# A change to a kernel

A Trainium2 kernel in raw Bass. Each change is traced through the code before it is run; then its result is given, and at the end why.

## The inputs

From the reference program:

~~~python
D_MODEL = 1024
BATCH = 1
SEQ = 512
DEPTH = 2
GRID_W = 64
CTX_LEN = 256
EPS = 1e-6
ADA_CHUNKS = 6
MLA_HEADS = 4
MLA_NOPE = 64
MLA_ROPE = 32
MLA_QK = MLA_NOPE + MLA_ROPE
MLA_V = 64
MLA_Q_LORA = 192
MLA_KV_LORA = 128
ROPE_THETA = 10000.0
Q_BLOCK = 128
GDN_HEADS = 4
GDN_DK = 128
GDN_DV = 128
GDN_CONV = 3
GDN_CHUNK = 64
POOL_WINDOWS = (2, 4, 8, 16)
POOL_GROUP = 64
POOL_WIDTH = POOL_GROUP * len(POOL_WINDOWS)
D_MIX = MLA_HEADS * MLA_V + GDN_HEADS * GDN_DV + POOL_WIDTH
N_EXPERTS = 16
EC_CAPACITY_FACTOR = 2
D_EXPERT = 512
IN_SPLITS = (MLA_Q_LORA, MLA_KV_LORA, MLA_ROPE,
             GDN_HEADS * GDN_DK, GDN_HEADS * GDN_DK, GDN_HEADS * GDN_DV, GDN_HEADS * GDN_DV,
             2 * GDN_HEADS, 2 * GDN_HEADS, POOL_WIDTH)
IN_COLS = sum(IN_SPLITS)
kernel_name = "hybrid_mla_gdn_pool_ecmoe_dit"
~~~

The reference program's inputs, by name, type and shape:

~~~text
x: float32 [1, 512, 1024]
c: float32 [1, 1024]
ctx: float32 [1, 256, 1024]
c_ctx: float32 [1024]
ada_w: float32 [2, 1024, 6144]
ada_b: float32 [2, 6144]
norm1_g: float32 [2, 1024]
norm2_g: float32 [2, 1024]
w_in: float32 [2, 1024, 2672]
mla_q_a_norm: float32 [2, 192]
mla_w_uq: float32 [2, 192, 384]
mla_kv_a_norm: float32 [2, 128]
mla_w_ukv: float32 [2, 128, 512]
mla_q_norm: float32 [2, 96]
mla_k_norm: float32 [2, 96]
gdn_conv_w: float32 [2, 3, 1536]
gdn_a_log: float32 [2, 2, 4]
gdn_dt_bias: float32 [2, 2, 4]
gdn_norm_g: float32 [2, 128]
pool_w: float32 [2, 4, 64, 64]
pool_scale: float32 [2, 256]
w_out: float32 [2, 1024, 1024]
moe_router: float32 [2, 1024, 16]
moe_w_gate: float32 [2, 16, 1024, 512]
moe_w_up: float32 [2, 16, 1024, 512]
moe_w_down: float32 [2, 16, 512, 1024]
~~~

## The kernel

This version passes the check below. Parts that the changes do not touch are left out, as marked.

~~~python
from contextlib import ExitStack
import numpy as np
import concourse.bass as bass
from concourse import mybir
F32 = mybir.dt.float32
ALU = mybir.AluOpType
ACT = mybir.ActivationFunctionType
AX = mybir.AxisListType
P = 128
D = 1024
KD = D // P
CTX = 256
SEQ = 512
T = CTX + SEQ
NT = T // P
CT = CTX // P
DEPTH = 2
EPS = 1e-6
GRID_W = 64
ROPE_THETA = 10000.0
H = 4
NOPE, ROPE, DV = 64, 32, 64
QK = NOPE + ROPE
Q_LORA, KV_LORA = 192, 128
GH = 4
WINDOWS = (2, 4, 8, 16)
PG = 64
PAD = 8
N_EXP = 16
F_EXP = 512
FK = F_EXP // P
CAP_L = 2 * SEQ // N_EXP
CAP_C = 2 * CTX // N_EXP
CAP = CAP_L + CAP_C
CTX_ROW = 32
PAIRS = N_EXP // 2
LEVELS = 7
HALF = P // 2
LENT = 4
FIRST_CHUNK = 8
SPARE = (2, 3)
LOG_EXP, SILU, SQRT = "natural_log_exp_and_others", "silu_and_others", "sqrt_and_others"
FIRST_MOE_SLOT = 4
WARM_SUM, WARM_NORM, WARM_TOP, WARM_GATHER = (8, 3), 4, (7, 17), (9, 5)
OUT_REST, OUT_GDN = (0, 1, 6, 7), (2, 3, 4, 5)
# ... lines 46 to 53 stand in the diff
ADA_ALL = [(l, g) for l in range(DEPTH) for g in range(ADA_LOADS)]
ADA_CHUNK = 6
ADA_LATE = ADA_FIRST + ADA_CHUNK * T // P
SPLITS = (Q_LORA, KV_LORA, ROPE, 512, 512, 512, 512, 8, 8, 256)
OFF = [int(x) for x in np.cumsum((0,) + SPLITS)]
SLOTS = 6
COL_DMAS = 10
PAR_DMAS = 13
CONST_DMAS = 4
SLOT_COLS = 256
BANKS = 8
KAB = ROPE + 16
SEGS = ((0, CTX), (CTX, SEQ))
COL_ADA, COL_N1, COL_N2, COL_CONV, COL_KV, COL_GN, COL_Q, COL_PS = 0, 48, 56, 64, 100, 101, 102, 104
N_COLS = 106
IN_LOADS = [("pool", OFF[9], OFF[10]), ("qlkv", 0, SLOT_COLS), ("kvr", SLOT_COLS, OFF[3])]
IN_LOADS += [("qkv%d" % j, OFF[3] + 256 * j, OFF[3] + 256 * (j + 1)) for j in range(6)]
IN_LOADS += [("z%d" % j, OFF[6] + 256 * j, OFF[6] + 256 * (j + 1)) for j in range(2)]
def shape_constants():
    s = np.arange(P)
    out = {"k_ident": np.eye(P, dtype=np.float32)}
    out["k_tri"] = np.stack([s[:, None] <= s[None, :], s[:, None] >= s[None, :]], 1).astype(np.float32)
    lev = np.zeros((P, 2, LEVELS, HALF), np.float32)
    half = HALF * (s // HALF)[:, None] + np.arange(HALF)[None, :]
    for n in range(LEVELS - 1):
        b = 1 << n
        same = (s[:, None] // (2 * b)) == (half // (2 * b))
        low_row, low_col = (s[:, None] // b) % 2 == 0, (half // b) % 2 == 0
        lev[:, 0, n] = same & ~low_row & low_col
        lev[:, 1, n] = same & low_row & ~low_col
    lev[:, :, LEVELS - 1] = (s[:, None] == half)[:, None, :]
    out["k_lev"] = lev
    slots = np.tile(np.arange(CAP_L, dtype=np.float32), (P, 1))
    tokens = s[:, None] + P * np.arange(SEQ // P)[None, :]
    groups = np.concatenate([s[:, None] % 32 == np.arange(32)[None, :], s[:, None] % 8 == np.arange(8)[None, :]], 1)
    out["k_iota"] = np.concatenate([slots, tokens.astype(np.float32), groups.astype(np.float32)], 1)
    n = ROPE // 4
    inv = np.float32(ROPE_THETA) ** (-np.arange(n, dtype=np.float32) / np.float32(n))
    t = np.arange(SEQ)
    ar = (t // GRID_W).astype(np.float32)[:, None] * inv
    ac = (t % GRID_W).astype(np.float32)[:, None] * inv
    cos = np.concatenate([np.cos(ar), np.cos(ar), np.cos(ac), np.cos(ac)], 1)
    sin = np.concatenate([-np.sin(ar), np.sin(ar), -np.sin(ac), np.sin(ac)], 1)
    tab = np.stack([cos, sin], 1).astype(np.float32)
    out["k_rope"] = np.ascontiguousarray(tab.reshape(SEQ // P, P, 2, ROPE).transpose(1, 0, 2, 3))
    pool = np.zeros((P, 2, 17), np.float32)
    for g, w in enumerate(WINDOWS):
        rows, c = slice(64 * (g % 2), 64 * (g % 2) + 64), g // 2
        for j in range(8):
            pool[rows, c, j] = w / (w - max(0, w // 2 - j))
            pool[rows, c, 8 + j] = w / (w - max(0, w // 2 - (8 - j)))
        pool[rows, c, 16] = 1.0 / w
    out["k_pool"] = pool
    return out
def build_program(nc, A, out):
    ctx = ExitStack()
    with ctx:
        def sb(name, shape):
            return ctx.enter_context(nc.sbuf_tensor(name, shape, F32))
        def sem(name):
            return ctx.enter_context(nc.semaphore(name))
        xT = sb("xT", [P, KD, T])
        hT = sb("hT", [P, KD, T])
        ring = sb("ring", [P, SLOTS, KD * SLOT_COLS])
        big = sb("big", [P, 12 * T])
        sz = sb("sz", [P, 4 * T])
        dT = sb("dT", [P, 2, T])
        arena = sb("arena", [P, 12 * T])
        ident = sb("ident", [P, P])
        ones = sb("ones", [P, P])
        tri = sb("tri", [P, 2, P])
        lev = sb("lev", [P, 2, LEVELS, HALF])
        wbuf = sb("wbuf", [P, 2 * GH * HALF])
        iota = sb("iota", [P, CAP_L + SEQ // P + 40])
        sum_of_32 = iota[:, CAP_L + SEQ // P:CAP_L + SEQ // P + 32]
        sum_of_8 = iota[0:32, CAP_L + SEQ // P + 32:]
        rope = sb("rope", [P, SEQ // P, 2, ROPE])
        poolc = sb("poolc", [P, 2, 17])
        pstage = sb("pstage", [P, P])
        cstage = arena[0:16, 11 * T:11 * T + P]
# ... lines 134 to 183 left out
        qkvT = at(big, 0, (12, T))
# ... lines 185 to 195 left out
        gQG = [[at(arena, (2 + 2 * q + d) * G1, (GH, P)) for d in range(2)] for q in range(2)]
# ... lines 197 to 201 left out
        gK = [at(arena, (14 + d) * G1, (GH, P)) for d in range(2)]
# ... lines 203 to 287 left out
        NAMES = ["zero", "pcol", "par", "mods1", "mods2", "rinv", "sq1", "sqd1", "hx1", "h1", "sq2", "sqd2", "hx2", "h2", "upad", "pool", "sqm",
                 "abw", "abraw", "abexp", "abln", "gbd", "row1", "rowr", "rowa", "row2", "nm", "rden", "cv1", "qkv", "lsq",
                 "lmul", "xg", "dex", "eb", "dm", "x0", "xd", "away", "ml", "qg", "osq", "mixd", "rmax",
# ... lines 291 to 314 left out
        def product_ready(eng, key, i=None):
            b, n, per = where[key]
            eng.wait_ge(bank_full[b], plus(n + 1, per, i))
            return psum[:, b, :]
# ... lines 319 to 336 left out
        def between(j, slot):
            out = []
            for what, d in BETWEEN[slot]:
                i = j + {"v": -1, "go": -1, "st": -1, "kr": 0, "ks": 0}.get(what, 1)
# ... lines 341 to 343 left out
        def row_products(l, j):
            return sum(2 + (2 if l == 0 or n >= CT else 0) for n in range(1, j))
        def tile_of(d, j):
            return j if d == 0 else (CT - 1 - j if j < CT else NT + CT - 1 - j)
# ... lines 348 to 368 left out
        def _(pe):
# ... lines 370 to 487 left out
            for l in range(DEPTH):
# ... lines 489 to 671 left out
                def gdn_piece(what, j, d):
                    i = tile_of(d, j)
# ... lines 674 to 679 left out
                    elif what == "kk":
                        heads(("kk", l, j, d), lambda o, h: pe.matmul(
                            o, lhsT=qkvT[:, GH + h, t], rhs=qkvT[:, GH + h, t], start=True, stop=True))
                    elif what == "qk" and use_o:
                        heads(("qk", l, j, d), lambda o, h: pe.matmul(
                            o, lhsT=qkvT[:, GH + h, t], rhs=qkvT[:, h, t], start=True, stop=True))
                    elif what == "kr":
                        if j == 0 and d == 0:
                            pe.wait_ge(s["qkv"], sum(len(qkv_segs(m)) for m in range(12)))
                        heads(("kr", l, j, d), lambda o, h: pe.transpose(o, qkvT[:, GH + h, t], ident[:, :]))
                    elif what == "ks":
                        if j:
                            evacuated(pe, ("st", l, j - 1, d))
                            pe.wait_ge(s["qg"], row_products(l, j) + d + 1)
                        b = claim(("ks", l, j, d))
                        for h in range(GH):
                            o = b[:, h * P:(h + 1) * P]
                            m = pe.matmul(o, lhsT=qkvT[:, 2 * GH + h, t], rhs=ident[:, :], is_transpose=True, start=True,
                                          stop=j == 0)
                            if j:
                                m = pe.matmul(o, lhsT=gK[d][:, h, :], rhs=minus_S[:, d, h, :], start=False, stop=True)
                        done(m, ("ks", l, j, d))
                    elif what == "v":
                        evacuated(pe, ("ks", l, j, d))
# ... lines 704 to 708 left out
                    elif what == "go" and use_o:
                        b = claim(("go", l, j, d))
                        if j:
                            pe.wait_ge(s["qg"], row_products(l, j) + 2 + d + 1)
                        evacuated(pe, ("v", l, j, d))
                        evacuated(pe, ("qk", l, j, d))
                        for h in range(GH):
                            o = b[:, h * P:(h + 1) * P]
                            if j:
                                pe.matmul(o, lhsT=minus_S[:, d, h, :], rhs=gQG[j % 2][d][:, h, :], start=True, stop=False)
                            m = pe.matmul(o, lhsT=gV[d][:, h, :], rhs=gE[j % 2][d][:, h, :], start=j == 0, stop=True)
                        done(m, ("go", l, j, d))
                    elif what == "st" and j < NT - 1:
                        evacuated(pe, ("v", l, j, d))
                        evacuated(pe, ("kr", l, j, d))
                        heads(("st", l, j, d), lambda o, h: pe.matmul(
                            o, lhsT=gKD[d][:, h, :], rhs=gV[d][:, h, :], start=True, stop=True))
                def gdn_between(j, slot):
                    for what, i, d in between(j, slot):
                        gdn_piece(what, i, d)
                    if j == 0 and slot in (1, 2):
                        gdn_piece("qk", 0, slot - 1)
# ... lines 731 to 786 left out
                def first_chunk(n):
# ... lines 788 to 796 left out
                    if n in (4, 5):
                        pe.wait_ge(s["lmul"], 2 * GH)
                        gdn_piece("kk", 0, n - 4)
# ... lines 800 to 889 left out
                def out_part(n, ks):
# ... lines 891 to 896 left out
                    for k in ks:
# ... lines 898 to 906 left out
                    if n % 2 and ks[-1] == OUT_GDN[-1]:
# ... lines 908 to 912 left out
                units = [(n, ks) for n in range(early) for ks in (OUT_REST[0:2], OUT_REST[2:4])]
# ... lines 914 to 974 left out
                def pair(claim_, done_, weights_, free_, here, i, nxt):
                    def by_rows(n, names):
                        banks, ws = [], []
                        for half in range(2):
                            w = [weights_(n + 2 * half + e, KD) for e in range(2)]
                            ws.append(w)
                            ks = range(half * KD // 2, (half + 1) * KD // 2)
                            for q in range(2):
# ... lines 983 to 985 left out
                                for k in ks:
                                    for e in range(2):
                                        m = pe.matmul(b[e * CAP_L:(e + 1) * CAP_L, 0:2 * P], lhsT=xs[:, k, e, 0:CAP_L],
                                                      rhs=w[e][:, 2 * (k - ks[0]) + q, :],
# ... lines 990 to 1162 left out
        def _(sp):
# ... lines 1164 to 1176 left out
            def spare_back(n, l):
                if slot_of[n] == SPARE[l] and n in range(spare_next[l], spare_next[l] + LENT):
                    for d in range(2):
                        evacuated(sp, ("kk", l, 0, d))
# ... lines 1181 to 1269 left out
        def _(act):
# ... lines 1271 to 1369 left out
            for l in range(DEPTH):
# ... lines 1371 to 1419 left out
                def middle_tap(m, gs=None):
                    for g in gs or qkv_segs(m):
# ... lines 1422 to 1424 left out
                        act.activation(qkvT[:, m, t0:t0 + w], b[:, 0:w], ACT.Copy, scale=cols[:, cc:cc + 1]
                                       ).then_inc(s["cv1"], 1)
                def silu(m):
# ... lines 1428 to 1430 left out
                    act.activation(qkvT[:, m, t0:T], qkvT[:, m, t0:T], ACT.Silu).then_inc(s["qkv"], len(qkv_segs(m)))
# ... lines 1432 to 1453 left out
                def lsquare(c):
# ... lines 1455 to 1458 left out
                    act.activation(l2b[:, c % 2, t0:T], qkvT[:, c, t0:T], ACT.Square).then_inc(s["lsq"], 1)
# ... lines 1460 to 1481 left out
                def gdn_piece(what, j, d):
                    if what == "g":
# ... lines 1484 to 1491 left out
                        if j:
                            q = gQG[j % 2][d].rearrange("p h c -> p (h c)")
                            act.activation(q, q, ACT.Exp)
                        act.wait_ge(s["away"], 2 * j + d + 1)
                        act.activation(e, e, ACT.Exp, scale=-1.0).then_inc(s["dex"], 1)
                def decay_rows(j, d):
                    if j >= 2 and (need_ctx or tile_of(d, j - 2) >= CT):
                        product_ready(act, ("go", l, j - 2, d))
                    elif j >= 2:
                        act.wait_ge(s["dex"], 2 * (j - 2) + d + 1)
                    act.dma_start(gQG[j % 2][d], gD[l][d, tile_of(d, j)].rearrange("h c -> (h c)").partition_broadcast(P)
# ... lines 1503 to 1665 left out
        def _(dve):
# ... lines 1667 to 1671 left out
            def norm(l, which, ks=range(KD)):
# ... lines 1673 to 1676 left out
                for k in ks:
# ... lines 1678 to 1709 left out
            for l in range(DEPTH):
# ... lines 1711 to 1805 left out
                def outer_taps(m, gs=None):
                    for g in gs or qkv_segs(m):
# ... lines 1808 to 1811 left out
                        a = qkvT[:, m, t0 + 1:t0 + n]
                        link(dve.scalar_tensor_tensor(out=a, in0=b[:, 0:n - 1], scalar=cols[:, COL_CONV + m:
                                                      COL_CONV + m + 1], in1=a, op0=ALU.mult, op1=ALU.add), l)
                        a = qkvT[:, m, t0:t0 + n - 1]
# ... lines 1816 to 1837 left out
                for m in range(8, 12):
                    outer_taps(m)
                    for c in (2 * m - 16, 2 * m - 15):
                        dve.wait_ge(s["rinv"], 2 + c)
                        t0 = SEGS[qkv_segs(c)[0]][0]
                        dve.tensor_tensor(qkvT[:, c, t0:T], qkvT[:, c, t0:T], l2b[:, c % 2, t0:T], ALU.mult
# ... lines 1844 to 1867 left out
                def gdn_piece(what, j, d):
                    i = tile_of(d, j)
                    use_o = need_ctx or i >= CT
                    key = (what, l, j, d)
                    if what == "g":
                        if j == 0:
                            b = product_ready(dve, key).rearrange("p (h c) -> p h c", h=GH)
                        else:
                            dve.wait_ge(s["gr%d" % d], 16 * j)
                            b = gQG[j % 2][d]
# ... lines 1878 to 1889 left out
                    elif what == "kk":
# ... lines 1891 to 1902 left out
                    elif what == "qk" and use_o:
# ... lines 1904 to 1908 left out
                    elif what == "kr":
                        b = product_ready(dve, key).rearrange("p (h c) -> p h c", h=GH)
                        dve.wait_ge(s["dex"], 2 * j + d + 1)
# ... lines 1912 to 1915 left out
                    elif what == "ks":
# ... lines 1917 to 1922 left out
                    elif what == "go" and use_o:
                        b = product_ready(dve, key).rearrange("p (h c) -> p h c", h=GH)
                        o = mixT[:, 2:2 + GH, i * P:(i + 1) * P]
                        first = [tile_of(1 - d, x) for x in range(NT)].index(i) > j
# ... lines 1927 to 1939 left out
                def gdn_between(j, slot):
                    for what, i, d in between(j, slot):
                        gdn_piece(what, i, d)
                    if j == 0 and slot in (1, 2):
                        gdn_piece("qk", 0, slot - 1)
# ... lines 1945 to 1952 left out
                def first_chunk(n):
# ... lines 1954 to 1965 left out
                    if n in (4, 5):
                        gdn_piece("kk", 0, n - 4)
# ... lines 1968 to 2155 left out
        def _(pool):
# ... lines 2157 to 2187 left out
            for l in range(DEPTH):
# ... lines 2189 to 2234 left out
                                   zeros.unsqueeze(1).to_broadcast([P, SEQ // P, D])).then_inc(s["scat"], 16)
                pool.wait_ge(s["par"], 16 * PAR_DMAS)
                jobs, units = row_jobs(l)
                for n, (kind, i) in enumerate(jobs):
                    pool.wait_ge(s["rowa"], n + 1)
                    r = rows[:, n % 2, :, :]
                    w = rown[:, 0 if kind == "k" else 1, :].unsqueeze(1).to_broadcast([P, H, QK])
                    m = pool.tensor_tensor(r, r, w, ALU.mult)
                    if i >= CT:
                        link(m, l)
                        x = r[:, :, NOPE:QK]
                        link(pool.tensor_tensor(rot1, x, rope[:, i - CT, 0, :].unsqueeze(1).to_broadcast(
                            [P, H, ROPE]), ALU.mult), l)
                        x4 = x.rearrange("p h (g a e) -> p h g a e", g=2, a=2)
                        s4 = rope[:, i - CT, 1, :].rearrange("p (g a e) -> p g a e", g=2, a=2)
                        for a in range(2):
                            link(pool.tensor_tensor(rot2[:, :, :, a, :], x4[:, :, :, 1 - a, :],
                                                    s4[:, :, a, :].unsqueeze(1).to_broadcast([P, H, 2, ROPE // 4]),
                                                    ALU.mult), l)
                        m = pool.tensor_tensor(x, rot1, rot2.rearrange("p h g a e -> p h (g a e)"), ALU.add)
                    m.then_inc(s["row2"], 1)
                pool.wait_ge(s["gbd"], 1)
                pool.wait_ge(s["lmul"], 2 * GH)
                product_ready(pool, ("gc", l))
                gX, gXC, gAO = lent_views(l)
                rows_of = [slice(r * HALF, (r + 1) * HALF) for r in range(2)]
                j_out = 0 if need_ctx else CT
                def decays(j):
                    for d in range(2):
                        pool.wait_ge(s["dex"], 2 * j + d + 1)
                        if j:
                            evacuated(pool, ("kk", l, j - 1, d))
                        i = tile_of(d, j)
                        pool.tensor_tensor(gEB[d] if j else gEB0[l][d], gE[j % 2][d] if j else gE0[l][d],
                                           gb[:, 1, i, d * GH:(d + 1) * GH].unsqueeze(2)
                                           .to_broadcast([P, GH, P]), ALU.mult).then_inc(s["eb"], 1)
                    if j:
                        one_sided(j)
                def one_sided(j):
                    for d in range(2):
                        if need_ctx or tile_of(d, j) >= CT:
                            pool.wait_ge(s["eb"], 2 * j + d + 1)
                            pool.tensor_tensor(gE[j % 2][d], gE[j % 2][d] if j else gE0[l][d],
                                               tri[:, d, :].unsqueeze(1).to_broadcast([P, GH, P]), ALU.mult
                                               ).then_inc(s["dm"], 1)
                def masked(n, j):
                    a = gA if j else gA0
                    first = a[:, :, 0:2, :] if n == 0 else a[:, :, GH:GH + 2, :]
                    second = a[:, :, 2:8:5, :] if n == 0 or n % 2 else a[:, :, 2:4, :]
                    mask = lev[:, :, n, :].unsqueeze(2).to_broadcast([P, 2, 2, HALF])
                    pool.tensor_tensor(gML[n % 2][:, :, 0:2, :], first, mask, ALU.mult)
                    pool.tensor_tensor(gML[n % 2][:, :, 2:4, :], second, mask, ALU.mult).then_inc(s["ml"], 1)
                def mask_read(j, n):
                    product_ready(pool, ("zo", l, j, n))
                    product_ready(pool, ("zd", l, j, n))
                def begin(j):
                    for d in range(2):
                        evacuated(pool, ("kk", l, j, d))
                    if j:
                        mask_read(j - 1, 4)
                    masked(0, j)
                    pool.wait_ge(s["ml"], (LEVELS - 1) * j + 1)
                    if j >= 2:
                        product_ready(pool, ("u6", l, j - 2))
                    pool.tensor_tensor(gXC[j % 2][:, :, XB[0]:XB[0] + GH, :], eye.unsqueeze(1).unsqueeze(1).to_broadcast(
                        [P, 2, GH, HALF]), gML[0], ALU.subtract).then_inc(s["x0"], 1)
                    if j:
                        mask_read(j - 1, 5)
                    masked(1, j)
                def third_mask(j):
                    product_ready(pool, ("t0o", l, j))
                    product_ready(pool, ("t0d", l, j))
                    pool.wait_ge(s["x0"], j + 1)
                    masked(2, j)
                def decay_state(j):
                    for d in range(2):
                        if need_ctx or tile_of(d, j) >= CT:
                            product_ready(pool, ("go", l, j, d))
                        else:
                            product_ready(pool, ("v", l, j, d))
# ... lines 2315 to 2329 stand in the diff
                        if need_ctx or i >= CT:
                            pool.tensor_tensor(gQG[j % 2][d], gQG[j % 2][d], qkvT[:, 0:GH, i * P:(i + 1) * P],
                                               ALU.mult).then_inc(s["qg"], 1)
                decays(0)
                begin(0)
                third_mask(0)
                pool.wait_ge(s["att"], 1)
                one_sided(0)
                pool.wait_ge(s["ml"], 3)
                if l == 0:
                    pool.wait_ge(s["dm"], 2)
                for d in range(2):
                    link(pool.memset(gX[rows_of[1 - d], d, :, rows_of[d]], 0.0), l)
                for j in range(NT):
                    if j:
                        third_mask(j)
                    for n in range(3, LEVELS - 1):
                        mask_read(j, n - 2)
# ... lines 2348 to 2353 stand in the diff
                        evacuated(pool, ("xb", l, j, d, LEVELS - 2))
                        evacuated(pool, ("x", l, j, d, LEVELS - 2))
# ... lines 2356 to 2361 stand in the diff
                            pool.wait_ge(s["dm"], 2 * (j + 1 - j_out) + 2)
                    x = gXC[j % 2]
                    for k in range(2):
                        r, o = rows_of[k], rows_of[1 - k]
                        link(pool.tensor_copy(gX[r, :, 0:2, r], x[o, :, XTB[0]:XTB[1] + 1, :]), l)
                        m = pool.tensor_copy(gX[r, :, 2:4, r], x[r, :, XTB[2]:XTB[3] + 1:5, :])
                        if k == 0:
                            link(m, l)
                        else:
                            m.then_inc(s["xd"], 1)
# ... lines 2372 to 2378 stand in the diff
                    m = pool.tensor_scalar(tokrow[:, j * CAP_L:(j + 1) * CAP_L], iota[:, 0:CAP_L], float(j * CAP_L),
                                           None, ALU.add)
                m.then_inc(s["tok"], 1)
                def scatter(p):
                    evacuated(pool, ("moe", l, "y0"), p)
                    evacuated(pool, ("moe", l, "y1"), p)
                    for e in range(2):
                        pool.wait_ge(s["scat"], 16 * (2 * p + e + 1))
                        of = idx[0:CAP_L, 1, p:p + 1] if e == 0 else idx_odd[:, p:p + 1]
                        pool.indirect_dma_start(accD, bass.IndirectOffsetOnAxis(ap=of, axis=0),
                                                ylat[e * CAP_L:(e + 1) * CAP_L, :], None, compute_op=ALU.add
                                                ).then_inc(s["scat"], 16)
                for p in range(PAIRS):
                    if p == 1:
                        product_ready(pool, ("first", l, "x3"))
                    elif p:
                        product_ready(pool, ("moe", l, "x3"), p - 2)
                    for g in reversed(segs):
                        dst, n = (xlat, 2 * CAP_L) if g else (xctx, 2 * CAP_C)
                        if p == 0:
                            pool.wait_ge(s["hrow"], 16 * len(segs))
                            pool.wait_ge(s["idx"], 1 if g else 2)
                        pool.indirect_dma_start(dst[0:n, :], None, hD[g],
                                                bass.IndirectOffsetOnAxis(ap=idx[0:n, g, p:p + 1], axis=0)
                                                ).then_inc(s["gath"], 16)
                    if p == 1 and l + 1 < DEPTH:
                        evacuated(pool, ("cols", l))
                        channel_parameters(pool, l + 1)
                        parameters(l + 1)
                    if p >= 2 and need_ctx:
                        if p == 2:
                            evacuated(pool, ("tk", l, 1))
                        scatter(p - 2)
                if need_ctx:
                    scatter(PAIRS - 2)
                    pool.wait_ge(s["scat"], 16 * (2 * PAIRS - 1))
                    pool.dma_start(sumrow, accD.rearrange("(i p) d -> p i d", p=P)).then_inc(s["arow"], 16)
    return where
def copy_slots(copy, b, xs, q, need_ctx, finish):
    lat = b[:, :, 0:2 * CAP_L].rearrange("p k (e c) -> p k e c", e=2)
    m = copy(xs[:, 2 * q:2 * q + 2, :, 0:CAP_L], lat)
    if need_ctx:
        con = b[:, :, 2 * CAP_L:2 * CAP].rearrange("p k (e c) -> p k e c", e=2)
        m = copy(xs[:, 2 * q:2 * q + 2, :, CAP_L:CAP], con)
    finish(m)
_INS = ["x", "c", "ctx", "c_ctx", "ada_w", "ada_b", "norm1_g", "norm2_g", "w_in", "mla_q_a_norm", "mla_w_uq",
        "mla_kv_a_norm", "mla_w_ukv", "mla_q_norm", "mla_k_norm", "gdn_conv_w", "gdn_a_log", "gdn_dt_bias",
        "gdn_norm_g", "pool_w", "pool_scale", "w_out", "moe_router", "moe_w_gate", "moe_w_up", "moe_w_down"]
def kernel(**inputs):
    import concourse.bacc as _bacc
    from concourse.bass_utils import run_bass_kernel_spmd as _run
    nc = _bacc.Bacc("TRN2", target_bir_lowering=False, num_devices=1)
    arrays, args = {}, {}
    for name, a in [(n, inputs[n]) for n in _INS] + list(shape_constants().items()):
        a = np.ascontiguousarray(a)
        arrays["in_" + name] = a
        args[name] = nc.dram_tensor("in_" + name, a.shape, mybir.dt.from_np(a.dtype), kind="ExternalInput").ap()
    out = nc.dram_tensor("out", (1, SEQ, D), F32, kind="ExternalOutput").ap()
    build_program(nc, args, out)
    r = _run(nc, [arrays], core_ids=[0])
    return r.results[0]["out"]
~~~

## The check

Each version is built for the chip and then run in the instruction-level simulator with its race detector on. The run must end, and the outputs must be finite and agree with the reference within bounds. A version can fail by a data race, a semaphore race, a deadlock, NaN or inf, wrong values, a read of memory that it has not written, or a refusal by the build. The simulator fills memory that was never written with NaN and refuses most reads of bytes that still belong to an earlier tile.

## Change 1, to the kernel above

~~~diff
--- before.py
+++ after.py
@@ -46,8 +46,8 @@
 OUT_EARLY = (3, 5)
 BETWEEN = (
     (("v", 0),), (("v", 1),), (("go", 0),), (("go", 1),), (("st", 0), ("st", 1)),
-    (("g", 0),), (("g", 1), ("kr", 0)), (), (("kk", 0),), (("ks", 0),), (("kk", 1), ("qk", 0)), (("qk", 1), ("kr", 1)),
-    (("ks", 1),))
+    (("g", 0),), (("g", 1), ("kr", 0)), (("kr", 1),), (("kk", 0),), (("kk", 1),), (("ks", 0),), (("qk", 0),),
+    (("ks", 1), ("qk", 1)))
 G_SLOTS = (6, 8)
 ADA_LOADS = 6 * D // 256
 ADA_FIRST = 2 * D // 256
@@ -2315,15 +2315,14 @@
                         x = minus_S[:, d, :, :]
                         pool.tensor_tensor(x, x, gt4[:, j % 2, d, 1, :].unsqueeze(2).to_broadcast([P, GH, P]), ALU.mult
                                            ).then_inc(s["sdec"], 1)
+                def decayed_keys(j, d):
+                    i = tile_of(d, j)
+                    if j >= 2:
+                        product_ready(pool, ("ks", l, j - 1, d))
+                    pool.wait_ge(s["dex"], 2 * j + d + 1)
+                    pool.tensor_tensor(gK[d], gQG[j % 2][d], qkvT[:, GH:2 * GH, i * P:(i + 1) * P], ALU.mult
+                                       ).then_inc(s["qg"], 1)
                 def queries(j):
-                    for d in range(2):
-                        i = tile_of(d, j)
-                        if j >= 2:
-                            product_ready(pool, ("ks", l, j - 1, d))
-                        pool.wait_ge(s["dex"], 2 * j + d + 1)
-                        pool.tensor_tensor(gK[d], gQG[j % 2][d],
-                                           qkvT[:, GH:2 * GH, i * P:(i + 1) * P], ALU.mult
-                                                  ).then_inc(s["qg"], 1)
                     pool.wait_ge(s["qg"], row_products(l, j) + 2)
                     for d in range(2):
                         i = tile_of(d, j)
@@ -2348,6 +2347,10 @@
                         masked(n, j)
                         if n == 3 and j >= 2:
                             decay_state(j - 1)
+                        if n >= 4 and j:
+                            decayed_keys(j, n - 4)
+                    if j:
+                        queries(j)
                     if j + 1 < NT:
                         decays(j + 1)
                     for d in range(2):
@@ -2356,6 +2359,8 @@
                         if j:
                             product_ready(pool, ("v", l, j - 1, d))
                     pool.wait_ge(s["ml"], (LEVELS - 1) * (j + 1))
+                    if j:
+                        pool.wait_ge(s["qg"], row_products(l, j + 1))
                     if j + 1 < NT:
                         pool.wait_ge(s["eb"], 2 * j + 4)
                         if j + 1 >= j_out:
@@ -2372,7 +2377,6 @@
                     pool.wait_ge(s["xd"], j + 1)
                     if j + 1 < NT:
                         begin(j + 1)
-                        queries(j + 1)
                 product_ready(pool, ("rt", l))
                 pool.memset(tkw, -2.0).then_inc(s["tok"], 1)
                 for j in range(SEQ // CAP_L):
~~~

### Trace

1. The hunks.
- Hunk 1, `BETWEEN`: slots 7 to 12 change order. `kr 1` moves from 11 to 7, `kk 1` from 10 to 9, `ks 0` from 9 to 10, `qk 0` from 10 to 11, `qk 1` from 11 to 12 behind `ks 1`. It touches the order on PE and DVE and the order of PSUM claims.
- Hunk 2: the `gK[d]` product leaves `queries` and becomes `decayed_keys(j, d)`. It touches `gK`, `gQG`, `qkvT`, `s["dex"]`, `s["qg"]` and the `ks` product.
- Hunk 3: Pool calls `decayed_keys(j, 0)` at n = 4, `decayed_keys(j, 1)` at n = 5, then `queries(j)`, before `decays(j + 1)`.
- Hunk 4: a new wait `s["qg"] >= row_products(l, j + 1)` before the `gX` copies.
- Hunk 5: `queries(j + 1)` leaves the end of trip j.

2. Indices in `between`. `ks` and `kr` take i = j; `v`, `go`, `st` take j - 1; `g`, `kk`, `qk` take j + 1. In trip j `between` now gives v(j-1), go(j-1), st(j-1), g(j+1,0), g(j+1,1), kr(j,0), kr(j,1), kk(j+1,0), kk(j+1,1), ks(j,0), qk(j+1,0), ks(j,1), qk(j+1,1). No piece is lost or doubled. The lines that place each slot among the level products `zo`, `zd`, `x`, `xb` are left out.

3. Counts on `s["qg"]`. The old code called `queries` for j = 1..5, and the new code makes the same increments in the same order: K0, K1, Q0, Q1.
- Layer 0: `row_products` is 0, 4, 8, 12, 16 for j = 1..5, and 20 for j = 6. In trip 3, K gives 9 and 10, Q gives 11 and 12. PE `ks` waits `8 + d + 1` = 9, 10; `go` waits 11, 12; the new wait is `row_products(0, 4)` = 12.
- Layer 1, where the formula drops the Q products of context tiles: j = 1 has `tile_of` 1 and 0, both below CT = 2, so only 2 increments come, and `row_products(1, 2)` = 2. j = 2 has tiles 2 and 5 and ends at 6. j = 5 has tiles 5 and 2 and ends at 18 = `row_products(1, 6)`.
Every new wait value is reached by Pool's own earlier instructions.

4. Does Q overwrite `gQG[j % 2][d]` under the K product that reads it? `queries` still begins with `pool.wait_ge(s["qg"], row_products(l, j) + 2)`, which covers both K products. The Trainium skill, GPSIMD Engine Reference, states that consecutive Pool instructions are no barrier between the cores; this line is a wait on the completion of the K products. It also separates the K increments from the Q increments. The new wait of hunk 4 separates Q(j) from K(j+1).

5. Is `gQG[j % 2][d]` ready for K? ACT runs `act.activation(q, q, ACT.Exp)` and then the activation with `then_inc(s["dex"], 1)`. `decayed_keys` keeps `pool.wait_ge(s["dex"], 2 * j + d + 1)`: 3 and 4 for j = 1, 11 and 12 for j = 5. `decays(j)` in trip j - 1 has already met these values.

6. Does K(j,d) overwrite `gK[d]` while ks(j-1,d) reads it? `product_ready(pool, ("ks", l, j - 1, d))` stays for j >= 2. For j = 1 the `if j:` in `ks` means ks(0) never reads `gK`. PE reads the new value after its `qg` wait. Both directions are ordered.

7. Does the later read collide with the refill DMA in `decay_rows(j + 2, d)`? It waits `product_ready(act, ("go", l, j, d))`, and `go` waits for Q(j,d), which follows K(j,d). In layer 1 with j + 2 = 3 the other branch applies: `act.wait_ge(s["dex"], 2 * (j - 2) + d + 1)`, which says nothing of K(1,d) reading `gQG[1][d]`. Another chain is needed. The DMA for tile 3 serves g(3,d), a piece of trip 2.
- Old order: K(1) came at the end of Pool trip 0, and PE ks(1,0) at slot 9 waited for it.
- New order: K(1,d) comes in Pool trip 1, before the `xd` increment of that trip, and the new wait `qg >= 2` stands before those copies. Anything that follows `xd` = 2 or ks(1,d) therefore follows K(1,d).
The line where ACT calls `decay_rows(3, d)` is left out. If it stands early in trip 1, the DMA is unordered against K(1,d); if it stands after a product that follows ks(1,d), it is ordered. The printed lines leave this open.

8. Can PE and Pool wait on each other? ks(j,0) at slot 10 needs K(j,0), which Pool issues after `mask_read(j, 2)`, that is `zo`/`zd` of level 2 in trip j. ks(j,1) at slot 12 needs `mask_read(j, 3)`. A cycle needs level 2 after slot 10 or level 3 after slot 12. Pool's `mask_read(j - 1, 4)` and `mask_read(j - 1, 5)` in `begin(j)` show levels 4 and 5 still follow in the same trip, and `decays(j + 1)` and kk(j+1) must precede `begin(j + 1)`. Slot 12 is the last slot. The level placement is left out, so the cycle is neither shown nor excluded; six levels over 13 slots likely put level 2 near slot 3 and level 3 near slot 5.

9. kk(j+1,1) at slot 9. On DVE its body is left out. Pool produces `eb` in `decays(j + 1)`, which comes after `mask_read(j, 3)`, the K products and `queries(j)`, and waits `dex >= 2(j+1) + d + 1`. Both `eb` increments come from the same call, so kk(j+1,0) at the unchanged slot 8 already needed `mask_read(j, 3)` done. Level 3 then reaches DVE's side before slot 8, which supports step 8. The inserted K and Q products wait only on ks(j-1), `dex` of tile j and `qg`, all from earlier work, so they add no cycle ahead of `eb`. `dex` for (j+1, 1) follows DVE's g(j+1,1), which must stand before slot 9: `BETWEEN` has it at slot 6.

10. kr(j,1) at slot 7. Its evacuation waits `dex >= 2j + 2`, met one trip earlier. `gKD[1]` was last read by st(j-1,1) at slot 4, the same relation that kr(j,0) at slot 6 has to st(j-1,0). DVE's `st` body is left out, but its `kr` piece starts with `product_ready(dve, key)`, a wait on a product that PE issues after st(j-1,1), so the write of `gKD[1]` follows that read. The `qkv` wait in kr(0,0) still precedes kr(0,1).

11. qk(j+1,1) behind ks(j,1). `gE[(j+1) % 2]` is masked by `one_sided(j + 1)` inside `decays(j + 1)`, last read by go(j-1) in slots 2 and 3, which for j >= 2 `decay_state(j - 1)` waits for at n = 3, where that tile has a `go`. The consumer go(j+1,d) runs two trips later behind `evacuated(pe, ("qk", l, j, d))`. If DVE's `qk` waits on `dm` by count, d = 0 still precedes d = 1.

12. Aliasing. `gK` lies at G1 blocks 14 and 15, `gQG` at 2 to 5. The other views are left out; `gX` and `gXC` are lent ring views. The lifetime of `gK` shrinks, so no new overlap arises from it. No new operand kind, shape or allocation appears, and Pool touches SBUF only.

13. Forecast. Counts agree in both layers and each printed hazard closes on a quoted wait. Two points rest on lines left out: the layer-1 refill of `gQG[1][d]` against K(1,d), a possible race, and the bank claims in the new slot order, a possible deadlock. Neither is shown by the printed lines. The riskiest new access is the later write of `gK[d]`, closed by `product_ready(pool, ("ks", l, j - 1, d))` and PE's `qg` wait. The version is expected to pass.

Verdict before the run: it passes the check (chance of passing: 64 in 100).

### Result

The version passed the check. It also gave the right result on a Trainium2 chip.

## Why change 1 passed

A near version failed with a data race:

~~~text
RaceCondition: Serialization hazard (Pool instruction with Q7 core 4 reading SBUF partitions 64-79 then Pool instruction with Q7 core 0 reading SBUF partitions 64-79): the earlier instruction is Pool instruction #250 and engine Pool is only synchronized with Pool instructions through #248 when the current instruction issues; two Q7 cores both reading, or both writing, the same 16 SBUF partitions at the same time can corrupt data and hang the Pool engine (seen on trn2 hardware). Make the Pool engine wait for the earlier instruction's completion before it issues the current one.
Earlier instruction:
[cut]
~~~

From that version to this one:

~~~diff
--- before.py
+++ after.py
@@ -2360,4 +2360,6 @@
                             product_ready(pool, ("v", l, j - 1, d))
                     pool.wait_ge(s["ml"], (LEVELS - 1) * (j + 1))
+                    if j:
+                        pool.wait_ge(s["qg"], row_products(l, j + 1))
                     if j + 1 < NT:
                         pool.wait_ge(s["eb"], 2 * j + 4)
~~~

The place most exposed is the pair of partition-crossing Pool copies near the end of each trip. `pool.tensor_copy(gX[r, :, 0:2, r], x[o, :, XTB[0]:XTB[1] + 1, :])` with k = 0 writes partitions 0-63 from partitions 64-127, so core 0 reads partitions 64-79. The change puts `queries(j)` shortly before these copies. Its products on `gQG[j % 2][d]` span all 128 partitions, so core 4 reads 64-79.

The rule comes from the message: two Q7 cores must not read the same 16 partitions at once, and Pool must wait for the earlier instruction's completion. On trn2 this has been seen to corrupt data and hang the engine, as the message says; no chip run of the near version is shown.

The line that keeps it right is `pool.wait_ge(s["qg"], row_products(l, j + 1))`, which covers both Q products. The near version lacked it: Pool was synchronized through #248 while #250 was open. The added line waits on `s["qg"]` alone, and `queries` already waits for both K products, so the open instruction is a Q product. It likely belongs to the last trip, where `j + 1 < NT` fails, `decays` does not run and the `eb` and `dm` waits are skipped; `ml` covers only earlier instructions.

In the old code `queries(j + 1)` stood at the end of trip j, ahead of the later `masked` calls of trip j + 1, the last of which that trip's `ml` wait covers.

The trace in hindsight. The trace reached the pass without the real role of hunk 4. Step 3 counted its value correctly (12 for j = 3 in layer 0, 18 at the end of layer 1), but step 4 read it as separating Q(j) from K(j+1); the crossing `gX` copy was not examined.

Step 13 names the later write of `gK[d]` as the riskiest access, while the near version failed at a partition-crossing `gX` copy.

Steps 7 to 12 rested on left-out lines; step 8 guessed level placement. The run settles the refill race and the deadlock for the checker.

To carry over. When full-width Pool instructions move in front of a Pool copy whose input and output lie in different partition halves, check that a Pool wait that covers their completion, or an explicit drain, stands before the copy on every trip, including the last, where guarded waits drop out.
